# A change to a kernel

A Trainium2 kernel in Tile. Each change is traced through the code before it is run; then its result is given, and at the end why.

## The inputs

From the reference program:

~~~python
D_MODEL = 2048
BATCH = 1
SEQ = 256
DEPTH = 1
HEAD_DIM = 128
ATTN_GROUPS = ((128, 1), (512, 4), (2048, 16))
HEADS_PER_GROUP = 4
N_ATTN_HEADS = HEADS_PER_GROUP * len(ATTN_GROUPS)
ATTN_WIDTH = N_ATTN_HEADS * HEAD_DIM
ATTN_OUT_WIDTH = HEADS_PER_GROUP * HEAD_DIM
ROPE_THETA = 10000.0
POOL_WINDOWS = (2, 4, 8, 16)
POOL_GROUP_DIM = D_MODEL // 8
POOL_WIDTH = len(POOL_WINDOWS) * POOL_GROUP_DIM
N_MEM = 256
MEM_HEADS = 4
MEM_HEAD_DIM = D_MODEL // 8
MEM_WIDTH = MEM_HEADS * MEM_HEAD_DIM
N_BRANCHES = 3
IN_COLS = POOL_WIDTH + 3 * ATTN_WIDTH + MEM_WIDTH + N_BRANCHES * D_MODEL
D_FF = 5632
EPS = 1e-6
NEG = -1e30
kernel_name = "hybrid_gated_pool_dilated_mem_encoder"
_drawn_inputs = setup_inputs
def setup_inputs(seed: int = 0) -> dict:
    key = jax.random.key(seed)
    ks = iter(jax.random.split(key, 32))
    L = DEPTH
    def w(shape, fan_in):
        return jax.random.normal(next(ks), shape, jnp.float32) * fan_in ** -0.5
    def gain(shape):
        return 1.0 + 0.02 * jax.random.normal(next(ks), shape, jnp.float32)
    return {
        "x": jax.random.normal(next(ks), (BATCH, SEQ, D_MODEL), jnp.float32),
        "mem": jax.random.normal(next(ks), (BATCH, N_MEM, D_MODEL), jnp.float32),
        "positions": jnp.broadcast_to(jnp.arange(SEQ, dtype=jnp.int32), (BATCH, SEQ)),
        "ffn1_norm": gain((L, D_MODEL)),
        "ffn1_w_gate": w((L, D_MODEL, D_FF), D_MODEL),
        "ffn1_w_up": w((L, D_MODEL, D_FF), D_MODEL),
        "ffn1_w_down": w((L, D_FF, D_MODEL), D_FF),
        "mix_norm": gain((L, D_MODEL)),
        "w_in": w((L, D_MODEL, IN_COLS), D_MODEL),
        "b_gate": 0.01 * jax.random.normal(next(ks), (L, N_BRANCHES * D_MODEL), jnp.float32),
        "pool_w": w((L, len(POOL_WINDOWS), POOL_GROUP_DIM, POOL_GROUP_DIM), POOL_GROUP_DIM),
        "pool_scale": gain((L, POOL_WIDTH)),
        "mem_norm": gain((L, D_MODEL)),
        "w_mem_kv": w((L, D_MODEL, 2 * MEM_WIDTH), D_MODEL),
        "w_up_pool": w((L, POOL_WIDTH, D_MODEL), POOL_WIDTH),
        "w_up_attn": w((L, ATTN_OUT_WIDTH, D_MODEL), ATTN_OUT_WIDTH),
        "w_up_mem": w((L, MEM_WIDTH, D_MODEL), MEM_WIDTH),
        "w_out": w((L, D_MODEL, D_MODEL), D_MODEL),
        "ffn2_norm": gain((L, D_MODEL)),
        "ffn2_w_gate": w((L, D_MODEL, D_FF), D_MODEL),
        "ffn2_w_up": w((L, D_MODEL, D_FF), D_MODEL),
        "ffn2_w_down": w((L, D_FF, D_MODEL), D_FF),
        "final_norm": gain((D_MODEL,)),
    }
def setup_inputs(seed=0):
    import zlib
    import numpy as np
    out = dict(_drawn_inputs(seed))
    spreads = {}
    factors = {'ffn1_norm': 6.409,
     'mix_norm': 5.801,
     'b_gate': 35.837,
     'pool_scale': 20.088,
     'mem_norm': 35.058,
     'ffn2_norm': 25.261,
     'final_norm': 21.102}
    for name, (base, spread) in spreads.items():
        noise = np.random.default_rng([zlib.crc32(name.encode()), seed]).standard_normal(out[name].shape)
        drawn = base * np.exp(spread * noise) if base else spread * noise
        out[name] = __import__('jax').numpy.asarray(drawn.astype(out[name].dtype))
    for name, factor in factors.items():
        out[name] = (out[name] * factor).astype(out[name].dtype)
    return out
~~~

## The kernel

This version passes the check below. Parts that the changes do not touch are left out, as marked.

~~~python
from contextlib import ExitStack
import numpy as np
import concourse.bass as bass
import concourse.tile as tile
from concourse import mybir
from concourse._compat import with_exitstack
F32 = mybir.dt.float32
F32R = mybir.dt.float32r
BF16 = mybir.dt.bfloat16
I32 = mybir.dt.int32
AF = mybir.ActivationFunctionType
ALU = mybir.AluOpType
AX = mybir.AxisListType
P = 128
S = 256
T = S // P
D = 2048
KB = D // P
DFF = 5632
CW = 512
NCH = D // CW
EPS = 1e-6
NEG = -1e30
HEADS = 4
GROUPS = ((128, 1), (512, 4), (2048, 16))
WINDOWS = (2, 4, 8, 16)
POOLW = 1024
ATTNW = 1536
MEMW = 1024
C_Q = POOLW
C_K = C_Q + ATTNW
C_V = C_K + ATTNW
C_M = C_V + ATTNW
C_G = C_M + MEMW
ROUND = 1.5 * 2.0 ** 23
ROUND_FAR = 1.5 * 2.0 ** 33
WARM = 9
SPREAD = 32
SEVEN = (0, 2, 4, 6)
QUARTERS = {3: (0,), 4: (1,), 5: (2,), 6: (3,)}
STEPS = (0, 1, *sum((((c, c + 1), c + 2) for c in range(9)), ()), (9, 11))
def turn_parts():
    from fractions import Fraction
    pi = Fraction(
        314159265358979323846264338327950288419716939937510582097494459230781640628620899,
        10 ** 80,
    )
    rest = 1 / (2 * pi)
    parts = []
    for bits in (14, 26, 38, 50, 62):
        n = int(rest * 2 ** bits)
        parts.append(float(n) / 2.0 ** bits)
        rest -= Fraction(n, 2 ** bits)
    return parts
@with_exitstack
def tile_encoder_layer(ctx: ExitStack, tc: tile.TileContext, a: dict, out: bass.AP):
    nc = tc.nc
    sb = ctx.enter_context(tc.tile_pool(name="sb", bufs=1))
    ps = ctx.enter_context(tc.tile_pool(name="ps", bufs=1, space=bass.MemoryType.PSUM))
    count = [0]
    def nm(s):
        count[0] += 1
        return f"{s}{count[0]}"
    def slot(shape, dtype=F32, name="slot"):
        return sb.tile(shape, dtype, tag="slot", bufs=14, name=nm(name))
    def lslot():
        return slot([P, 2, 4, S], F32R, "lhs")
    def tmp(shape, name="tmp", dtype=F32):
        return sb.tile(shape, dtype, tag="tmp", bufs=4, name=nm(name))
    def half_tmp(shape, dtype, name):
        return sb.tile(shape, dtype, tag="half", bufs=2, name=nm(name))
    def small(shape, name="sm"):
        return sb.tile(shape, F32, tag="small", bufs=10, name=nm(name))
    def psum(i, shape, name="bank"):
        return ps.tile(shape, F32, tag=f"p{i}", bufs=1, name=nm(name))
    turn = {"acc": 0, "bank": 0}
    def acc_banks(sets=((0, 1), (2, 3))):
        turn["acc"] += 1
        return [psum(i, [P, CW], "acc") for i in sets[turn["acc"] % len(sets)]]
    def bank(shape, among=(4, 5, 6, 7)):
        turn["bank"] += 1
        return psum(among[turn["bank"] % len(among)], shape)
    def split(hi, lo, src, scale=None):
        if scale is None:
            nc.scalar.activation(hi, src, AF.Copy)
            nc.vector.tensor_sub(lo, src, hi.bitcast(F32))
        else:
            nc.scalar.activation(hi, src, AF.Copy, scale=scale)
            nc.vector.scalar_tensor_tensor(lo, src, scale, hi.bitcast(F32), op0=ALU.mult, op1=ALU.subtract)
    def operands():
        return [sb.tile([P, 2, CW], F32R, tag=tag, bufs=4, name=nm(tag)) for tag in ("wh", "wl")]
    def kept(wf, n):
        halves = [operands() for _ in range(2)]
        for i, (wh, wl) in enumerate(halves):
            m = min(2, n - 2 * i)
            split(wh[:, :m], wl[:, :m], wf[:, 2 * i : 2 * i + m])
        return halves
    def weights(w, row, col):
        wf = sb.tile([P, 4, CW], F32, tag="wf", bufs=3, name=nm("wf"))
        nc.sync.dma_start(out=wf, in_=w[col // CW, row // CW].rearrange("p (k c) -> p k c", k=4))
        return kept(wf, 4)
    def pair_weights(w, cols, j, seven, piece=2, beside=()):
        wf = sb.tile([P, 4, CW], F32, tag="wf", bufs=3, name=nm("wf"))
        beside = list(beside)
        halves = [operands() for _ in range(2)] if piece < 2 else None
        for n in range(2):
            block = w[n][cols[n] // CW, j // 2].rearrange("p (k c) -> p k c", k=4)
            for k in range(0, 2, piece):
                if beside:
                    beside.pop(0)()
                r = slice(2 * n + k, 2 * n + k + piece)
                nc.sync.dma_start(out=wf[:, r], in_=block[:, 2 * (j % 2) + k : 2 * (j % 2) + k + piece])
                if piece < 2:
                    wh, wl = halves[n]
                    split(wh[:, k : k + 1], wl[:, k : k + 1], wf[:, r])
        if not seven:
            return halves or kept(wf, 4)
        sums = slot([P, 4, CW], F32, "sums")
        nc.vector.tensor_add(sums[:, 0:2], wf[:, 1:3], wf[:, 3:4].to_broadcast([P, 2, CW]))
        nc.vector.tensor_add(sums[:, 2], sums[:, 0], wf[:, 2])
        nc.vector.tensor_add(sums[:, 3], sums[:, 2], wf[:, 0])
        th, tl = slot([P, 4, CW], F32R, "sumsh"), slot([P, 4, CW], F32R, "sumsl")
        for r in (slice(0, 2), slice(2, 4)):
            nc.scalar.activation(th[:, r], sums[:, r], AF.Copy)
            nc.vector.tensor_sub(tl[:, r], sums[:, r], th[:, r].bitcast(F32))
        return *kept(wf, 3), (th, tl)
    later = []
    pending = set()
    def queue(*work, soon=False):
        later.extend((f, soon) for f in work)
    def pop(ticks):
        due = max([k + 1 for k, (_, soon) in enumerate(later) if soon], default=0)
        n = max(-(-due // ticks), -(-len(later) // SPREAD))
        for _ in range(min(n, len(later))):
            later.pop(0)[0]()
    def flush():
        while later:
            later.pop(0)[0]()
    def gemm(lhs, w, row, col, last=False, sets=((0, 1), (2, 3))):
        parts = acc_banks(sets)
        n = 4 * len(lhs)
        order = []
        for kb in range(0, n, 4):
            order += [[(kb + k, t) for t in range(T)] for k in range(4)]
        if last:
            tail = sum(order[-6:], [])
            order = order[:-6] + [[x for x in tail if x[1] == t] for t in range(T)]
        W = {}
        for pairs in order:
            for kb, t in pairs:
                if kb // 4 not in W:
                    W[kb // 4] = weights(w, row + kb * P, col)
                L = lhs[kb // 4]
                if t == 0 and kb % 4 == 0 and id(L) in pending:
                    flush()
                if t == 0 and kb:
                    pop(n - kb)
                wh, wl = W[kb // 4][kb // 2 % 2]
                k = kb % 4
                hi = L[:, 0, k, t * P : (t + 1) * P]
                lo = L[:, 1, k, t * P : (t + 1) * P]
                nc.tensor.matmul(parts[t], lo, wh[:, k % 2], start=kb == 0, stop=False)
                nc.tensor.matmul(parts[t], hi, wh[:, k % 2], start=False, stop=False)
                nc.tensor.matmul(parts[t], hi, wl[:, k % 2], start=False, stop=kb == n - 1)
        return parts
    SEVEN_PRODUCTS = {
        "q1": (2, 1), "q7": (5, 5), "q5": (4, 4), "q6": (6, 6), "q2": (0, 0), "q4": (1, 7), "q3": (7, 2),
    }
    EIGHT_PRODUCTS = {"q2": (0, 0), "q4": (1, 0), "q3": (0, 1), "q8": (1, 1)}
    BANK = {"q1": 0, "q6": 1, "q7": 2, "q5": 3, "q2": 4, "q4": 5, "q3": 6, "q8": 7}
    def pair_gemm(lhs, w, cols, order, sevens, out, after_seven=(), before=None, pieces=None):
        pop(1)
        Q = {}
        def product(q, lhsh, lhsl, wh, wl, first, final):
            if q not in Q:
                Q[q] = psum(BANK[q], [P, CW], q)
            nc.tensor.matmul(Q[q], lhsl, wh, start=first, stop=False)
            nc.tensor.matmul(Q[q], lhsh, wh, start=False, stop=False)
            nc.tensor.matmul(Q[q], lhsh, wl, start=False, stop=final)
        def block(W, b):
            wh, wl = W[min(b // 2, 2)]
            i = b - 4 if b >= 4 else b % 2
            return wh[:, i], wl[:, i]
        def left_block(j, k, t):
            has, L = lhs[j]
            if has:
                return L[:, 0, 2 * k + t], L[:, 1, 2 * k + t]
            tile, half = L
            tok = slice(t * P, (t + 1) * P)
            return tile[:, 0, 2 * half + k, tok], tile[:, 1, 2 * half + k, tok]
        def steps(j, W):
            if j in sevens:
                L = lhs[j][1]
                for q, (i, b) in SEVEN_PRODUCTS.items():
                    yield q, (L[:, 0, i], L[:, 1, i]), block(W, b)
            else:
                for q, (t, n) in EIGHT_PRODUCTS.items():
                    for k in range(2):
                        yield q, left_block(j, k, t), block(W, 2 * n + k)
        total = {q: 0 for q in BANK}
        for j in order:
            if j in sevens:
                for q in SEVEN_PRODUCTS:
                    total[q] += 1
            else:
                for q in EIGHT_PRODUCTS:
                    total[q] += 2
        uses = {q: 0 for q in BANK}
        left = sum(7 if j in sevens else 8 for j in order)
        for j in order:
            if id(lhs[j]) in pending:
                flush()
            beside = before(j) if before is not None else ()
            W = pair_weights(w, cols, j, j in sevens, pieces(j) if pieces else 2, beside or ())
            for q, left_ops, right_ops in steps(j, W):
                uses[q] += 1
                product(q, *left_ops, *right_ops, uses[q] == 1, uses[q] == total[q])
                left -= 1
                if uses[q] == total[q]:
                    finish(q, Q, out)
                if left:
                    pop(left)
            if j == sevens[-1]:
                queue(*after_seven, soon=True)
    def finish(q, Q, out):
        (c11, c21), (c12, c22) = [[out[n][:, t] for t in range(T)] for n in range(2)]
        if q == "q1":
            nc.scalar.activation(c11, Q["q1"], AF.Copy)
        elif q == "q6":
            Q["v"] = half_tmp([P, CW], F32, "v")
            nc.vector.tensor_sub(Q["v"], Q["q6"], c11)
            nc.vector.tensor_sub(c21, Q["q7"], Q["v"])
            nc.vector.tensor_add(c12, Q["q5"], Q["v"])
            nc.vector.tensor_sub(c22, Q["q5"], c21)
        elif q not in ("q7", "q5"):
            c = {"q2": c11, "q4": c21, "q3": c12, "q8": c22}[q]
            nc.vector.tensor_add(c, Q[q], c)
    one = sb.tile([P, 1], F32, name="one")
    nc.vector.memset(one, 1.0)
    nc.scalar.activation(one, one, AF.Copy)
    idle_in = slot([P, CW], BF16, "idle")
    nc.vector.memset(idle_in, 0.0)
    idle_out = psum(7, [P, CW], "idle")
    for _ in range(WARM):
        nc.tensor.matmul(idle_out, idle_in[:, :P], idle_in, start=True, stop=True)
    gains = sb.tile([P, 4 * KB + 8], F32, name="gains")
    nc.sync.dma_start(out=gains, in_=a["gains"])
    g_ffn1, g_mix, g_mem, g_ffn2 = (gains[:, i * KB : (i + 1) * KB] for i in range(4))
    pool_scale = gains[:, 4 * KB :]
    ident = sb.tile([P, P], F32, name="ident")
    nc.gpsimd.memset(ident, 1.0)
    nc.gpsimd.affine_select(
        out=ident, in_=ident, pattern=[[-1, P]], base=0, channel_multiplier=1, compare_op=ALU.is_equal, fill=0.0
    )
    X = sb.tile([P, T, D], F32, name="X")
    def pair_tiles():
        kept, tiles = [], []
        for j in range(KB // 2):
            if j in SEVEN:
                tiles.append((True, slot([P, 2, 8, P], F32R, "seven")))
            else:
                if len(kept) % 2 == 0:
                    shared = lslot()
                kept.append(j)
                tiles.append((False, (shared, (len(kept) - 1) % 2)))
        return tiles
    def fill_pair(place, src, gain, early=False):
        seven, L = place
        if not seven:
            tile, half = L
            def part(k):
                j = 2 * half + k
                split(tile[:, 0, j], tile[:, 1, j], src()[:, k], gain[:, k : k + 1])
            return [lambda k=k: part(k) for k in range(2)]
        F = tmp([P, 8, P], "blocks")
        def own(k):
            nc.scalar.activation(
                F[:, 2 * k : 2 * k + 2], src()[:, k].rearrange("p (t c) -> p t c", t=T), AF.Copy, scale=gain[:, k : k + 1]
            )
        def sums():
            nc.vector.tensor_sub(F[:, 4], F[:, 3], F[:, 1])
            nc.vector.tensor_sub(F[:, 5], F[:, 2], F[:, 3])
            nc.vector.tensor_sub(F[:, 6], F[:, 2], F[:, 4])
            nc.vector.tensor_sub(F[:, 7], F[:, 0], F[:, 6])
        def parts(r):
            split(L[:, 0, r], L[:, 1, r], F[:, r])
        if early:
            def one(k):
                own(k)
                parts(slice(2 * k, 2 * k + 2))
            return [lambda: one(0), lambda: one(1), sums, lambda: parts(slice(4, 8))]
        return [lambda: own(0), lambda: own(1), sums, lambda: parts(slice(0, 8))]
    def turn_steps(src, half, among, then):
        state = {}
        def one(k, t):
            if not state:
                state["b"] = bank([P, 2, S], among)
            c = (2 * half + k) * P
            nc.tensor.transpose(state["b"][:, k, t * P : (t + 1) * P], src[:, t, c : c + P], ident)
        return [lambda k=k, t=t: one(k, t) for k in range(2) for t in range(T)] + then(lambda: state["b"])
    def turned_lhs(src, among, gain=None):
        L = lslot()
        pending.add(id(L))
        def then(half):
            def part(b, k=slice(0, 2)):
                r = slice(2 * half + k.start, 2 * half + k.stop)
                split(L[:, 0, r], L[:, 1, r], b()[:, k], None if gain is None else gain[:, r])
                if half and k.stop == 2:
                    pending.discard(id(L))
            if gain is None:
                return lambda b: [lambda: part(b)]
            return lambda b: [lambda k=k: part(b, slice(k, k + 1)) for k in range(2)]
        return L, [f for half in range(2) for f in turn_steps(src, half, among, then(half))]
    def turned_pairs(places, n, src, among, gain):
        pieces = []
        for half in range(2):
            place = places[2 * n + half]
            pending.add(id(place))
            g = gain[:, 2 * half : 2 * half + 2]
            pieces += turn_steps(src, half, among, lambda b, place=place, g=g: fill_pair(place, b, g))
            pieces.append(lambda place=place: pending.discard(id(place)))
        return pieces
    def turn_pieces(dst, src):
        to = dst.rearrange("p k (t i c) -> p t k i c", t=T, c=32)
        frm = src.rearrange("p t (k j c) -> p t k j c", j=4, c=32)
        def piece(i):
            for j in range(4):
                nc.vector.transpose(to[32 * j : 32 * j + 32, :, :, i], frm[32 * i : 32 * i + 32, :, :, j])
        return [lambda i=i: piece(i) for i in range(4)]
    def transposed(src, gain=None):
        L = lslot()
        pending.add(id(L))
        y = tmp([P, 4, S], "turned")
        def split_piece(half):
            r = slice(2 * half, 2 * half + 2)
            if gain is None:
                split(L[:, 0, r], L[:, 1, r], y[:, r])
            else:
                for j in range(2 * half, 2 * half + 2):
                    split(L[:, 0, j], L[:, 1, j], y[:, j], gain[:, j : j + 1])
            if half:
                pending.discard(id(L))
        queue(*turn_pieces(y, src))
        queue(*(lambda half=half: split_piece(half) for half in range(2)))
        return L
    def sumsq(ssq, t, n, src):
        junk = half_tmp([P, CW], BF16, "junk")
        nc.scalar.activation(junk, src, AF.Square, accum_out=ssq[:, t, n : n + 1])
    def rstd_tile(nt=T):
        return sb.tile([P, nt], F32, tag="rstd", bufs=4, name=nm("rstd"))
    def rstd_of(ssq, nt=T, r=None):
        if r is None:
            r = rstd_tile(nt)
        v, q = small([P, nt]), small([P, nt])
        nc.vector.reduce_sum(v, ssq, axis=AX.X)
        nc.vector.tensor_scalar(v, v, 1.0 / D, EPS, op0=ALU.mult, op1=ALU.add)
        nc.scalar.activation(q, v, AF.Sqrt)
        nc.vector.reciprocal(r, q)
        nc.vector.tensor_mul(q, r, r)
        nc.vector.tensor_mul(q, q, v)
        nc.vector.tensor_scalar(q, q, -0.5, 1.5, op0=ALU.mult, op1=ALU.add)
        nc.vector.tensor_mul(r, r, q)
        return r
    def late_rstd(ssq):
        r = rstd_tile()
        queue(lambda: rstd_of(ssq, r=r))
        return r
    def ssq_tile():
        return sb.tile([P, T, NCH], F32, tag="ssq", bufs=2, name=nm("ssq"))
    lhs1 = pair_tiles()
    ssq1 = ssq_tile()
    rstd1 = []
    xts = []
    def load_x(j):
        if j % 4 == 0:
            xts.append(slot([P, 8, S], F32, "xt"))
        xt = xts[-1][:, 2 * (j % 4) : 2 * (j % 4) + 2]
        step = 1 if j == 0 else 2
        fill = fill_pair(lhs1[j], lambda: xt, g_ffn1[:, 2 * j : 2 * j + 2], early=j == 0)
        def part(k):
            nc.sync.dma_start(out=xt[:, k : k + step], in_=a["xT"][:, 2 * j + k : 2 * j + k + step, :])
            for f in fill[:1] if step == 1 else fill:
                f()
            del fill[:1]
            if step == 1 and k == 1:
                queue(*fill)
        def rows(q):
            t, half = q // 2, slice((q % 2) * D // 2, (q % 2 + 1) * D // 2)
            nc.sync.dma_start(out=X[:, t, half], in_=a["x"][t * P : (t + 1) * P, half])
            def squares():
                for n in (2 * (q % 2), 2 * (q % 2) + 1):
                    sumsq(ssq1, t, n, X[:, t, n * CW : (n + 1) * CW])
            queue(squares)
        pieces = [lambda k=k: part(k) for k in range(0, 2, step)]
        return pieces + [lambda q=q: rows(q) for q in QUARTERS.get(j, ())]
    def ffn(lhs, rstd, w_gate, w_up, w_down, after_chunk, operand=None, first=None, side={}):
        hT = {}
        turns = []
        def up(c, after_down, before_down):
            nonlocal turns
            opening = c == 0 and first is not None
            kw = dict(before=first, pieces=lambda j: 1 if j == 0 else 2) if opening else {}
            g, u = tmp([P, T, CW], "gate"), tmp([P, T, CW], "up")
            sevens = SEVEN[-1:] if c == 0 else SEVEN[2::2] if c == 1 else SEVEN
            order = (1, 0, 3, 2, 5, 4, 6, 7) if after_down else range(KB // 2)
            pair_gemm(lhs, (w_gate, w_up), (c * CW, c * CW), order, sevens, (g, u), turns, **kw)
            if opening:
                queue(lambda: rstd.append(rstd_of(ssq1)), soon=True)
            def silu(t):
                nc.scalar.activation(g[:, t], g[:, t], AF.Silu, scale=rstd[0][:, t : t + 1])
            def product(t):
                nc.vector.scalar_tensor_tensor(
                    u[:, t], u[:, t], rstd[0][:, t : t + 1], g[:, t], op0=ALU.mult, op1=ALU.mult
                )
            queue(*(lambda t=t, f=f: f(t) for t in range(T) for f in (silu, product)), soon=True)
            hT[c], turns = turned_lhs(u, (4, 5) if before_down else (0, 1))
            if before_down:
                queue(*turns)
                turns = []
        def down(chunks, pieces, final):
            operands = [hT.pop(c) for c in range(*chunks)]
            for n in range(NCH):
                if pieces:
                    queue(*pieces[n], soon=True)
                acc = gemm(operands, w_down, chunks[0] * CW, n * CW, last=final and n == NCH - 1 and first is None)
                def residual(t, n=n, acc=acc):
                    xs = X[:, t, n * CW : (n + 1) * CW]
                    nc.vector.scalar_tensor_tensor(xs, acc[t], 0.5, xs, op0=ALU.mult, op1=ALU.add)
                    if final:
                        after_chunk(n, t)
                queue(*(lambda t=t, f=residual: f(t) for t in range(T)), soon=True)
                if final and operand is not None:
                    operand(n)
        for i, step in enumerate(STEPS):
            if isinstance(step, int):
                up(step, i > 0 and not isinstance(STEPS[i - 1], int), not isinstance(STEPS[i + 1], int))
            else:
                down(step, side.get(i, ()), i == len(STEPS) - 1)
    rope = sb.tile([P, T, 2, P], F32, name="rope")
    H = 64
    def rope_pieces():
        freq = tmp([P, H], "freq")
        pos_i = sb.tile([P, T], I32, name="pos_i")
        pos = small([P, T], "pos")
        work = slot([P, 14, T * H], F32, "angle")
        hi_r = slot([P, T * H], F32R, "hi_r")
        whole = slot([P, 10, T * H], F32, "whole")
        ang, hi, lo, acc = work[:, 10], work[:, 11], work[:, 12], work[:, 13]
        prod = work[:, :10]
        def load():
            nc.sync.dma_start(out=freq, in_=a["freq"])
            nc.sync.dma_start(out=pos_i, in_=a["positions"])
        def angles():
            nc.vector.tensor_copy(pos, pos_i)
            for t in range(T):
                nc.vector.tensor_scalar(ang[:, t * H : (t + 1) * H], freq, pos[:, t : t + 1], None, op0=ALU.mult)
            nc.vector.tensor_copy(hi_r, ang)
            nc.vector.tensor_copy(hi, hi_r.bitcast(F32))
            nc.vector.tensor_sub(lo, ang, hi)
            for i, part in enumerate(turn_parts()):
                nc.vector.tensor_scalar(work[:, i], lo, part, None, op0=ALU.mult)
                nc.vector.tensor_scalar(work[:, 5 + i], hi, part, None, op0=ALU.mult)
        def within(m):
            nc.vector.tensor_scalar(whole, prod, m, -m, op0=ALU.add, op1=ALU.add)
            nc.vector.tensor_sub(prod, prod, whole)
        def wrap(x):
            nc.vector.tensor_scalar(whole[:, 0], x, ROUND, -ROUND, op0=ALU.add, op1=ALU.add)
            nc.vector.tensor_sub(x, x, whole[:, 0])
        def total():
            nc.vector.tensor_add(acc, work[:, 4], work[:, 9])
            wrap(acc)
            for i in (3, 8, 2, 7, 1, 6, 0, 5):
                nc.vector.tensor_add(acc, acc, work[:, i])
                wrap(acc)
        def tables():
            quarter = ang
            nc.vector.tensor_scalar_add(quarter, acc, 0.25)
            wrap(quarter)
            scale = float(np.float32(2 * np.pi))
            for t in range(T):
                c, s = quarter[:, t * H : (t + 1) * H], acc[:, t * H : (t + 1) * H]
                nc.scalar.activation(rope[:, t, 0, :H], c, AF.Sin, scale=scale)
                nc.scalar.activation(rope[:, t, 0, H:], c, AF.Sin, scale=scale)
                nc.scalar.activation(rope[:, t, 1, :H], s, AF.Sin, scale=-scale)
                nc.scalar.activation(rope[:, t, 1, H:], s, AF.Sin, scale=scale)
        return [load, angles, lambda: within(ROUND_FAR), lambda: within(ROUND), total, tables]
    mem_lhs_in = []
    mem_rstd = []
    def mem_pieces():
        ssq = ssq_tile()
        rows, columns = {}, {}
        def load(t=None, n=None):
            if t is not None:
                rows[t] = slot([P, D], F32, "mem")
                nc.sync.dma_start(out=rows[t], in_=a["mem"][t * P : (t + 1) * P, :])
            else:
                columns[n] = tmp([P, 4, S], "xt")
                nc.sync.dma_start(out=columns[n], in_=a["memT"][:, 4 * n : 4 * n + 4, :])
        def squares(t, n):
            sumsq(ssq, t, n, rows[t][:, n * CW : (n + 1) * CW])
            if (t, n) == (T - 1, NCH - 1):
                mem_rstd.append(rstd_of(ssq))
        def operand(n, k):
            if k == 0:
                mem_lhs_in.append(lslot())
            L, j = mem_lhs_in[n], 4 * n + k
            split(L[:, 0, k], L[:, 1, k], columns[n][:, k], g_mem[:, j : j + 1])
        def operands(n):
            return [lambda k=k: operand(n, k) for k in range(4)]
        def all_squares(t):
            return [lambda n=n: squares(t, n) for n in range(NCH)]
        return [
            [lambda: load(n=0), lambda: load(t=0)],
            [lambda: load(n=1), lambda: load(t=1), *operands(0), *all_squares(0)],
            [lambda: load(n=2), lambda: load(n=3), *operands(1), *all_squares(1)],
            [*operands(2), *operands(3)],
        ]
    def side_work():
        return {len(STEPS) - 1: mem_pieces()}
    lhs_mix = []
    ssq2 = ssq_tile()
    def after1(n, t):
        src = X[:, :, n * CW : (n + 1) * CW]
        sumsq(ssq2, t, n, src[:, t])
    def operand1(n):
        src = X[:, :, n * CW : (n + 1) * CW]
        L, pieces = turned_lhs(src, (4, 5, 6, 7), g_mix[:, 4 * n : 4 * n + 4])
        lhs_mix.append(L)
        queue(*[lambda: None] * 2, *pieces, soon=True)
    ffn(
        lhs1, rstd1, a["ffn1_w_gate"], a["ffn1_w_up"], a["ffn1_w_down"], after1,
        operand1, first=load_x, side=side_work(),
    )
    rstd2 = late_rstd(ssq2)
    def scaled_copy(dst, acc, r):
        def copy(t):
            nc.scalar.activation(dst[:, t], acc[t], AF.Copy, scale=r[:, t : t + 1])
        queue(*(lambda t=t: copy(t) for t in range(T)), soon=True)
    def scaled_split(dst, acc, r):
        def part(t):
            split(dst[:, 0, t], dst[:, 1, t], acc[t], r[:, t : t + 1])
        queue(*(lambda t=t: part(t) for t in range(T)), soon=True)
    w_in = a["w_in"]
    mem_lhs = [lslot() for _ in range(2)]
    THREE = ((1, 0), (0, 0), (0, 1))
    def mem_head(qT, kT, v, h, L):
        state = {}
        def scores():
            b = bank([P, T, S])
            for t in range(T):
                for db in range(2):
                    j = 2 * h + db
                    for x, y in THREE:
                        nc.tensor.matmul(
                            b[:, t], qT[:, x, j, t * P : (t + 1) * P], kT[:, y, j],
                            start=db == 0 and x == 1, stop=db == 1 and y == 1,
                        )
            mx, den = small([P, T]), small([P, T])
            scale = 256 ** -0.5
            nc.vector.reduce_max(mx, b, axis=AX.X)
            nc.vector.tensor_scalar(mx, mx, -scale, None, op0=ALU.mult)
            p = half_tmp([P, T, S], F32, "pm")
            for t in range(T):
                nc.scalar.activation(
                    p[:, t], b[:, t], AF.Exp, bias=mx[:, t : t + 1], scale=scale, accum_out=den[:, t : t + 1]
                )
            nc.vector.reciprocal(den, den)
# ... lines 568 to 570 left out
        def turn(mb, t):
            if mb == t == 0:
                state["y"] = bank([P, 2, S])
            nc.tensor.transpose(
                state["y"][:, mb, t * P : (t + 1) * P], state["p"][:, t, mb * P : (mb + 1) * P], ident
            )
        def parts():
            pT = state["pT"] = tmp([P, 2, 2, S], "pTs", F32R)
            split(pT[:, 0], pT[:, 1], state["y"])
        def values(db):
            if db == 0:
                state["b"] = bank([P, 2, S])
            c = h * 2 * P + db * P
            for mb in range(2):
                for x, z in THREE:
                    nc.tensor.matmul(
                        state["b"][:, db], v[:, x, mb, c : c + P], state["pT"][:, z, mb],
                        start=mb == 0 and x == 1, stop=mb == 1 and z == 1,
                    )
        def result(L):
            j = 2 * h
            split(L[:, 0, j : j + 2], L[:, 1, j : j + 2], state["b"])
        turns = [lambda mb=mb, t=t: turn(mb, t) for t in range(T) for mb in range(2)]
        return [scores], [*turns, parts], [lambda: values(0), lambda: values(1), lambda L=L: result(L)]
    for n in range(2):
        acc = gemm(mem_lhs_in, a["w_mem_kv"], 0, n * CW)
# ... lines 597 to 599 left out
        acc = gemm(mem_lhs_in, a["w_mem_kv"], 0, MEMW + n * CW)
        v = slot([P, 2, T, CW], F32R, "vm")
        scaled_split(v, acc, mem_rstd[0])
        acc = gemm(lhs_mix, w_in, 0, C_M + n * CW)
# ... lines 604 to 610 left out
        queue(lambda n=n: pending.discard(id(mem_lhs[n])))
# ... lines 612 to 614 left out
    def convert_band(g):
        nc.scalar.activation(band[:, g : g + 2], band_f[:, g : g + 2], AF.Copy)
    queue(*(lambda g=g: convert_band(g) for g in (0, 2)))
    pool_lhs = [lslot(), lslot()]
    def pooling(n, u):
# ... lines 620 to 642 left out
        L = pool_lhs[n]
# ... lines 644 to 660 left out
        acc = gemm(lhs_mix, w_in, 0, n * CW)
        u = slot([P, 2, T, CW], F32R, "u")
        scaled_split(u, acc, rstd2)
        queue(lambda n=n, u=u: pooling(n, u))
        queue(lambda n=n: pending.discard(id(pool_lhs[n])))
    merged = [slot([P, T, 2 * CW], F32, "merged") for _ in range(2)]
    def merged_chunk(n):
        return merged[n // 2][:, :, (n % 2) * CW : (n % 2 + 1) * CW]
    def gated(i, n, lhs, w_up, first, beside=None):
        bg = half_tmp([P, CW], F32, "bg")
        nc.sync.dma_start(
            out=bg, in_=a["b_gate"][:, i * D + n * CW : i * D + (n + 1) * CW].partition_broadcast(P)
        )
        acc = gemm(lhs_mix, w_in, 0, C_G + i * D + n * CW)
        g = tmp([P, T, CW], "gate")
        def gate(t, acc=acc):
            nc.vector.scalar_tensor_tensor(
                g[:, t], acc[t], rstd2[:, t : t + 1], bg, op0=ALU.mult, op1=ALU.add
            )
            nc.scalar.activation(g[:, t], g[:, t], AF.Sigmoid)
# ... lines 681 to 685 left out
        def merge(t):
            if first:
                nc.vector.tensor_mul(m[:, t], y[t], g[:, t])
            else:
                nc.vector.tensor_mul(g[:, t], y[t], g[:, t])
                nc.vector.tensor_add(m[:, t], m[:, t], g[:, t])
# ... lines 692 to 697 left out
    def scale_rope():
        for t in range(T):
            nc.vector.tensor_scalar(rope[:, t], rope[:, t], rstd2[:, t : t + 1], None, op0=ALU.mult)
# ... lines 701 to 727 left out
        acc = gemm(lhs_mix, w_in, 0, C_V + g * CW)
# ... lines 729 to 743 left out
        scale = 128 ** -0.5
# ... lines 745 to 754 left out
    def turned_scores(state):
        def one(k, t):
            if k == t == 0:
                state["pT"] = tmp([P, 4, S], "pT")
            if k % 2 == t == 0:
                state["b"] = bank([P, 2, S])
            nc.tensor.transpose(
                state["b"][:, k % 2, t * P : (t + 1) * P], state["p"][:, t, k * P : (k + 1) * P], ident
            )
        def copy(k):
            nc.scalar.activation(state["pT"][:, k : k + 2], state["b"], AF.Copy)
        return [
            f for k in (0, 2)
            for f in [lambda i=i, t=t: one(i, t) for i in (k, k + 1) for t in range(T)] + [lambda k=k: copy(k)]
        ]
    def mix_values(h, pT):
        b = bank([P, S])
        cols = slice(h * P, (h + 1) * P)
        for mb in range(T):
            nc.tensor.matmul(b, values[0][:, mb, cols], pT[:, mb], start=mb == 0, stop=False)
        for g in (1, 2):
            for t in range(T):
                blk = slice(t * P, (t + 1) * P)
                nc.tensor.matmul(
                    b[:, blk], values[g][:, t, cols], pT[:, 1 + g, blk], start=False, stop=g == 2 and t == T - 1
                )
        split(attn_lhs[0][:, 0, h], attn_lhs[0][:, 1, h], b)
    for n in range(NCH):
        state = {}
        queue(lambda h=n, state=state: scores(h, state))
        queue(*[lambda: None] * 5, *turned_scores(state))
        gated(2, n, mem_lhs, a["w_up_mem"], False, lambda h=n, state=state: mix_values(h, state["pT"]))
    pending.add(id(attn_lhs[0]))
    queue(lambda: pending.discard(id(attn_lhs[0])))
    merged_lhs = []
    for n in range(NCH):
        gated(1, n, attn_lhs, a["w_up_attn"], False)
        merged_lhs.append(transposed(merged_chunk(n)))
    lhs3 = pair_tiles()
    ssq3 = ssq_tile()
    for n in range(NCH):
        acc = gemm(merged_lhs, a["w_out"], 0, n * CW)
        xs = X[:, :, n * CW : (n + 1) * CW]
        def residual(t, n=n, acc=acc, xs=xs):
            nc.vector.tensor_add(xs[:, t], acc[t], xs[:, t])
            sumsq(ssq3, t, n, xs[:, t])
        queue(*(lambda t=t, f=residual: f(t) for t in range(T)), soon=True)
        queue(*turned_pairs(lhs3, n, xs, (4, 5, 6, 7) if n < NCH - 1 else (0, 1), g_ffn2[:, 4 * n : 4 * n + 4]), soon=n < NCH - 1)
    rstd3 = late_rstd(ssq3)
    ssq4 = ssq_tile()
    gains4 = []
    XG = []
    def after2(n, t):
        c = slice(n * CW, (n + 1) * CW)
        if n == 0 and t == 0:
            gains4.append(slot([P, D], F32, "gf"))
            XG.extend(slot([P, D], F32, "xg") for _ in range(T))
            nc.sync.dma_start(out=gains4[0], in_=a["final_norm"].partition_broadcast(P))
        gf = gains4[0]
        sumsq(ssq4, t, n, X[:, t, c])
        nc.vector.tensor_mul(XG[t][:, c], X[:, t, c], gf[:, c])
        if n == 2 and t == T - 1:
            nc.scalar.activation(one, ssq4[:, 0, :1], AF.Sqrt)
        if n == NCH - 1:
            r = rstd_of(ssq4[:, t : t + 1], 1)
            rows = slice(t * P, (t + 1) * P)
            for c0, c1, c2 in ((0, 640, 1024), (1024, 1664, 2048)):
                nc.vector.tensor_scalar(XG[t][:, c0:c1], XG[t][:, c0:c1], r, None, op0=ALU.mult)
                nc.scalar.activation(XG[t][:, c1:c2], XG[t][:, c1:c2], AF.Copy, scale=r)
                (nc.scalar if c0 else nc.sync).dma_start(out=out[rows, c0:c2], in_=XG[t][:, c0:c2])
    ffn(lhs3, [rstd3], a["ffn2_w_gate"], a["ffn2_w_up"], a["ffn2_w_down"], after2)
    flush()
_MATRICES = [
# ... lines 828 to 830 left out
def _token_order():
    r = np.arange(16).reshape(4, 4).T.reshape(-1)
    return (r[:, None] + 16 * np.arange(S // 16)).reshape(-1)
def _constants():
# ... lines 835 to 841 left out
    for w in WINDOWS:
        lo, hi = np.clip(i - w // 2, 0, S), np.clip(i + w // 2 + 1, 0, S)
        inside = (i[:, None] >= lo) & (i[:, None] < hi)
        bands.append(inside - (hi - lo) * np.eye(S))
        counts.append(hi - lo)
    band = np.stack(bands).astype(np.float32).reshape(4, T, P, S).transpose(2, 0, 1, 3)
    inv = np.float32(1) / np.stack(counts).astype(np.float32)
# ... lines 849 to 855 left out
def kernel(**inputs):
# ... lines 857 to 859 left out
    order = _token_order()
    x = i["x"][0][order]
    def columns(v):
        return v.reshape(-1, P).T
    def blocks(v):
        return v.reshape(S, KB, P).transpose(2, 1, 0)
    def tiles(w):
        k, n = w.shape
        w = w.reshape(k // CW, 4, P, n // CW, CW).transpose(3, 0, 2, 1, 4)
        return w.reshape(n // CW, k // CW, P, 4 * CW)
# ... lines 870 to 887 left out
    args = {
        k[3:]: nc.dram_tensor(k, v.shape, mybir.dt.from_np(v.dtype), kind="ExternalInput").ap()
        for k, v in arrays.items()
    }
    out = nc.dram_tensor("out", (S, D), F32, kind="ExternalOutput").ap()
# ... lines 893 to 899 left out
~~~

## The check

Each version is built for the chip and then run in the instruction-level simulator with its race detector on. The run must end, and the outputs must be finite and agree with the reference within bounds. A version can fail by a data race, a semaphore race, a deadlock, NaN or inf, wrong values, a read of memory that it has not written, or a refusal by the build. The simulator fills memory that was never written with NaN and refuses most reads of bytes that still belong to an earlier tile. Tile gives a tile its slot at its first write; tiles of one tag take their slots in the order in which the code first writes them, while other ready work may be reordered; a deadlock over slots is found when the kernel is built. The race detector takes semaphore waits and drains, with what follows from them, as order. Queue order serves between TensorE's matmuls and transposes, except in the row-tile case below; on another engine it does not order a compute instruction's write after an earlier compute instruction's read, whatever the distance. It also counts as data races, when nothing orders them, two engines on one PSUM bank and 32-partition quadrant, reads included; two matmuls from different row tiles of one tiling mode into one bank and quadrant; and two Pool instructions in which different Q7 cores both read or both write the same 16 partitions, the cores being counted from each operand's start partition. A wait on an engine's compute instruction covers its earlier compute instructions. Most reads of SBUF or PSUM bytes last written under another tensor's name are refused, padding included.

## Change 1, to the kernel above

~~~diff
--- before.py
+++ after.py
@@ -36,9 +36,10 @@
 ROUND_FAR = 1.5 * 2.0 ** 33
 WARM = 9
 SPREAD = 32
-SEVEN = (0, 2, 4, 6)
+SEVEN = (1, 3, 4, 6, 7)
 QUARTERS = {3: (0,), 4: (1,), 5: (2,), 6: (3,)}
-STEPS = (0, 1, *sum((((c, c + 1), c + 2) for c in range(9)), ()), (9, 11))
+HID = DFF // CW
+BETWEEN = 4
 def turn_parts():
     from fractions import Fraction
     pi = Fraction(
@@ -57,6 +58,7 @@
     nc = tc.nc
     sb = ctx.enter_context(tc.tile_pool(name="sb", bufs=1))
     ps = ctx.enter_context(tc.tile_pool(name="ps", bufs=1, space=bass.MemoryType.PSUM))
+    dr = ctx.enter_context(tc.tile_pool(name="dr", bufs=1, space=bass.MemoryType.DRAM))
     count = [0]
     def nm(s):
         count[0] += 1
@@ -88,7 +90,7 @@
             nc.scalar.activation(hi, src, AF.Copy, scale=scale)
             nc.vector.scalar_tensor_tensor(lo, src, scale, hi.bitcast(F32), op0=ALU.mult, op1=ALU.subtract)
     def operands():
-        return [sb.tile([P, 2, CW], F32R, tag=tag, bufs=4, name=nm(tag)) for tag in ("wh", "wl")]
+        return [sb.tile([P, 2, CW], F32R, tag=tag, bufs=6, name=nm(tag)) for tag in ("wh", "wl")]
     def kept(wf, n):
         halves = [operands() for _ in range(2)]
         for i, (wh, wl) in enumerate(halves):
@@ -168,7 +170,7 @@
     }
     EIGHT_PRODUCTS = {"q2": (0, 0), "q4": (1, 0), "q3": (0, 1), "q8": (1, 1)}
     BANK = {"q1": 0, "q6": 1, "q7": 2, "q5": 3, "q2": 4, "q4": 5, "q3": 6, "q8": 7}
-    def pair_gemm(lhs, w, cols, order, sevens, out, after_seven=(), before=None, pieces=None):
+    def pair_gemm(lhs, w, cols, order, sevens, out, after_seven=(), before=None, pieces=None, between=()):
         pop(1)
         Q = {}
         def product(q, lhsh, lhsl, wh, wl, first, final):
@@ -207,6 +209,9 @@
                     total[q] += 2
         uses = {q: 0 for q in BANK}
         left = sum(7 if j in sevens else 8 for j in order)
+        done = 0
+        between = list(between)
+        places = [BETWEEN + (7 * len(sevens) - 1 - BETWEEN) * i // max(1, len(between) - 1) for i in range(len(between))]
         for j in order:
             if id(lhs[j]) in pending:
                 flush()
@@ -218,6 +223,10 @@
                 left -= 1
                 if uses[q] == total[q]:
                     finish(q, Q, out)
+                done += 1
+                while places and done >= places[0]:
+                    places.pop(0)
+                    between.pop(0)()
                 if left:
                     pop(left)
             if j == sevens[-1]:
@@ -252,7 +261,7 @@
     nc.gpsimd.affine_select(
         out=ident, in_=ident, pattern=[[-1, P]], base=0, channel_multiplier=1, compare_op=ALU.is_equal, fill=0.0
     )
-    X = sb.tile([P, T, D], F32, name="X")
+    XD = [[dr.tile([P, CW], F32, name=f"x{n}{t}") for t in range(T)] for n in range(NCH)]
     def pair_tiles():
         kept, tiles = [], []
         for j in range(KB // 2):
@@ -371,6 +380,7 @@
     ssq1 = ssq_tile()
     rstd1 = []
     xts = []
+    rows_of = []
     def load_x(j):
         if j % 4 == 0:
             xts.append(slot([P, 8, S], F32, "xt"))
@@ -386,24 +396,35 @@
                 queue(*fill)
         def rows(q):
             t, half = q // 2, slice((q % 2) * D // 2, (q % 2 + 1) * D // 2)
-            nc.sync.dma_start(out=X[:, t, half], in_=a["x"][t * P : (t + 1) * P, half])
+            if q % 2 == 0:
+                rows_of.append(slot([P, D], F32, "x"))
+            X = rows_of[t]
+            nc.sync.dma_start(out=X[:, half], in_=a["x"][t * P : (t + 1) * P, half])
             def squares():
                 for n in (2 * (q % 2), 2 * (q % 2) + 1):
-                    sumsq(ssq1, t, n, X[:, t, n * CW : (n + 1) * CW])
+                    sumsq(ssq1, t, n, X[:, n * CW : (n + 1) * CW])
+                    nc.gpsimd.dma_start(out=XD[n][t], in_=X[:, n * CW : (n + 1) * CW])
             queue(squares)
         pieces = [lambda k=k: part(k) for k in range(0, 2, step)]
         return pieces + [lambda q=q: rows(q) for q in QUARTERS.get(j, ())]
-    def ffn(lhs, rstd, w_gate, w_up, w_down, after_chunk, operand=None, first=None, side={}):
+    def x_chunk(n):
+        xs = tmp([P, T, CW], "xs")
+        for t in range(T):
+            nc.sync.dma_start(out=xs[:, t], in_=XD[n][t])
+        return xs
+    def ffn(lhs, rstd, w_gate, w_up, w_down, after_chunk, operand=None, first=None, side=()):
         hT = {}
         turns = []
-        def up(c, after_down, before_down):
+        def up(c):
             nonlocal turns
             opening = c == 0 and first is not None
             kw = dict(before=first, pieces=lambda j: 1 if j == 0 else 2) if opening else {}
             g, u = tmp([P, T, CW], "gate"), tmp([P, T, CW], "up")
-            sevens = SEVEN[-1:] if c == 0 else SEVEN[2::2] if c == 1 else SEVEN
-            order = (1, 0, 3, 2, 5, 4, 6, 7) if after_down else range(KB // 2)
-            pair_gemm(lhs, (w_gate, w_up), (c * CW, c * CW), order, sevens, (g, u), turns, **kw)
+            sevens = SEVEN[-1:] if c == 0 else SEVEN[2:] if c == 1 else SEVEN
+            order = [j for j in range(KB // 2) if j not in sevens]
+            order = order + list(sevens) if c == 0 else list(sevens) + order
+            between = down_pieces(c - 2) if c > 1 else ()
+            pair_gemm(lhs, (w_gate, w_up), (c * CW, c * CW), order, sevens, (g, u), turns, between=between, **kw)
             if opening:
                 queue(lambda: rstd.append(rstd_of(ssq1)), soon=True)
             def silu(t):
@@ -413,29 +434,41 @@
                     u[:, t], u[:, t], rstd[0][:, t : t + 1], g[:, t], op0=ALU.mult, op1=ALU.mult
                 )
             queue(*(lambda t=t, f=f: f(t) for t in range(T) for f in (silu, product)), soon=True)
-            hT[c], turns = turned_lhs(u, (4, 5) if before_down else (0, 1))
-            if before_down:
+            hT[c], turns = turned_lhs(u, (0, 1) if c < HID - 1 else (4, 5))
+            if c == HID - 1:
                 queue(*turns)
-                turns = []
-        def down(chunks, pieces, final):
-            operands = [hT.pop(c) for c in range(*chunks)]
-            for n in range(NCH):
-                if pieces:
-                    queue(*pieces[n], soon=True)
-                acc = gemm(operands, w_down, chunks[0] * CW, n * CW, last=final and n == NCH - 1 and first is None)
-                def residual(t, n=n, acc=acc):
-                    xs = X[:, t, n * CW : (n + 1) * CW]
-                    nc.vector.scalar_tensor_tensor(xs, acc[t], 0.5, xs, op0=ALU.mult, op1=ALU.add)
-                    if final:
-                        after_chunk(n, t)
-                queue(*(lambda t=t, f=residual: f(t) for t in range(T)), soon=True)
-                if final and operand is not None:
-                    operand(n)
-        for i, step in enumerate(STEPS):
-            if isinstance(step, int):
-                up(step, i > 0 and not isinstance(STEPS[i - 1], int), not isinstance(STEPS[i + 1], int))
-            else:
-                down(step, side.get(i, ()), i == len(STEPS) - 1)
+        def down_pieces(c):
+            L = hT.pop(c)
+            W = {}
+            def piece(n, t):
+                if t == 0:
+                    W[n] = weights(w_down, c * CW, n * CW)
+                b = psum(7, [P, CW], "down")
+                for k in range(4):
+                    wh, wl = W[n][k // 2]
+                    hi = L[:, 0, k, t * P : (t + 1) * P]
+                    lo = L[:, 1, k, t * P : (t + 1) * P]
+                    nc.tensor.matmul(b, lo, wh[:, k % 2], start=k == 0, stop=False)
+                    nc.tensor.matmul(b, hi, wh[:, k % 2], start=False, stop=False)
+                    nc.tensor.matmul(b, hi, wl[:, k % 2], start=False, stop=k == 3)
+                y = half_tmp([P, CW], F32, "y")
+                nc.scalar.activation(y, b, AF.Copy, scale=0.5)
+                nc.gpsimd.dma_start(out=XD[n][t], in_=y, accum_op=ALU.add)
+            return [lambda n=n, t=t: piece(n, t) for n in range(NCH) for t in range(T)]
+        for c in range(HID):
+            up(c)
+        operands = [hT.pop(c) for c in (HID - 2, HID - 1)]
+        for n in range(NCH):
+            if side:
+                queue(*side[n], soon=True)
+            xs = x_chunk(n)
+            acc = gemm(operands, w_down, (HID - 2) * CW, n * CW, last=n == NCH - 1 and first is None)
+            def residual(t, n=n, acc=acc, xs=xs):
+                nc.vector.scalar_tensor_tensor(xs[:, t], acc[t], 0.5, xs[:, t], op0=ALU.mult, op1=ALU.add)
+                after_chunk(n, t, xs)
+            queue(*(lambda t=t, f=residual: f(t) for t in range(T)), soon=True)
+            if operand is not None:
+                operand(n, xs)
     rope = sb.tile([P, T, 2, P], F32, name="rope")
     H = 64
     def rope_pieces():
@@ -515,21 +548,18 @@
             [lambda: load(n=2), lambda: load(n=3), *operands(1), *all_squares(1)],
             [*operands(2), *operands(3)],
         ]
-    def side_work():
-        return {len(STEPS) - 1: mem_pieces()}
     lhs_mix = []
     ssq2 = ssq_tile()
-    def after1(n, t):
-        src = X[:, :, n * CW : (n + 1) * CW]
-        sumsq(ssq2, t, n, src[:, t])
-    def operand1(n):
-        src = X[:, :, n * CW : (n + 1) * CW]
+    def after1(n, t, xs):
+        nc.gpsimd.dma_start(out=XD[n][t], in_=xs[:, t])
+        sumsq(ssq2, t, n, xs[:, t])
+    def operand1(n, src):
         L, pieces = turned_lhs(src, (4, 5, 6, 7), g_mix[:, 4 * n : 4 * n + 4])
         lhs_mix.append(L)
         queue(*[lambda: None] * 2, *pieces, soon=True)
     ffn(
         lhs1, rstd1, a["ffn1_w_gate"], a["ffn1_w_up"], a["ffn1_w_down"], after1,
-        operand1, first=load_x, side=side_work(),
+        operand1, first=load_x, side=mem_pieces(),
     )
     rstd2 = late_rstd(ssq2)
     def scaled_copy(dst, acc, r):
@@ -793,10 +823,11 @@
     lhs3 = pair_tiles()
     ssq3 = ssq_tile()
     for n in range(NCH):
+        xs = x_chunk(n)
         acc = gemm(merged_lhs, a["w_out"], 0, n * CW)
-        xs = X[:, :, n * CW : (n + 1) * CW]
         def residual(t, n=n, acc=acc, xs=xs):
             nc.vector.tensor_add(xs[:, t], acc[t], xs[:, t])
+            nc.gpsimd.dma_start(out=XD[n][t], in_=xs[:, t])
             sumsq(ssq3, t, n, xs[:, t])
         queue(*(lambda t=t, f=residual: f(t) for t in range(T)), soon=True)
         queue(*turned_pairs(lhs3, n, xs, (4, 5, 6, 7) if n < NCH - 1 else (0, 1), g_ffn2[:, 4 * n : 4 * n + 4]), soon=n < NCH - 1)
@@ -804,15 +835,15 @@
     ssq4 = ssq_tile()
     gains4 = []
     XG = []
-    def after2(n, t):
+    def after2(n, t, xs):
         c = slice(n * CW, (n + 1) * CW)
         if n == 0 and t == 0:
             gains4.append(slot([P, D], F32, "gf"))
             XG.extend(slot([P, D], F32, "xg") for _ in range(T))
             nc.sync.dma_start(out=gains4[0], in_=a["final_norm"].partition_broadcast(P))
         gf = gains4[0]
-        sumsq(ssq4, t, n, X[:, t, c])
-        nc.vector.tensor_mul(XG[t][:, c], X[:, t, c], gf[:, c])
+        sumsq(ssq4, t, n, xs[:, t])
+        nc.vector.tensor_mul(XG[t][:, c], xs[:, t], gf[:, c])
         if n == 2 and t == T - 1:
             nc.scalar.activation(one, ssq4[:, 0, :1], AF.Sqrt)
         if n == NCH - 1:
~~~

### Trace

1. The hunks in order.
   - Constants: `SEVEN = (1, 3, 4, 6, 7)`; `STEPS` goes, `HID` = 11 and `BETWEEN = 4` come in.
   - A DRAM pool `dr`; tags `wh` and `wl` go from 4 to 6 buffers.
   - `pair_gemm`: calls the `between` pieces at step counts in `places`.
   - `X` (SBUF) is replaced by `XD[n][t]`, eight DRAM tiles.
   - `load_x`: rows land in two `slot` tiles, then are copied to `XD` from the Pool queue.
   - `x_chunk`: reads `XD` into a `tmp` tile.
   - `up`: new `sevens` and `order`; transposes in banks 0, 1, or in 4, 5 for the last chunk.
   - `down_pieces`: bank 7, a `half` tile, an accumulating DMA into `XD`; a shorter tail loop.
   - `after1`, `operand1`, the `w_out` loop and `after2` take `xs`.

2. Space. `X` gave back 2 × 2048 × 4 = 16,384 bytes per partition. Each `wh` or `wl` buffer is 2 × 512 × 4 = 4,096 bytes; two more of each cost 16,384. The SBUF total is unchanged and DRAM tiles take none.

3. `slot` counts. `pair_tiles` now makes 5 seven tiles plus 2 shared ones for the three pairs 0, 2, 5: seven slots, against six before. During chunk 0 the others are idle_in, two `xt`, two rows tiles and the three sums tiles. When pair 7's sums are written, idle_in and the first `xt` have had their last readers issued, so 7 + 1 + 2 + 3 = 13 of 14. In a middle chunk: 7, hT[c-2], hT[c-1] and 3 sums = 12. No slot cycle shows.

4. Bank 7. For c ≥ 2, `order = list(sevens) + order`, so 35 seven steps come first. `places` is 4 + 30·i // 7 for i = 0..7: 4, 8, 12, 16, 21, 25, 29, 34. All lie below 35. `BANK["q8"]` is 7, and q8 is absent from `SEVEN_PRODUCTS`, so `Q["q8"]` is first written at step 36 or later. Is a down piece ever interleaved with an open q8 group? No; `done >= places[0]` empties the list by step 34. The preceding chunk's q8 was read by its `tensor_add` before, and tag p7 with one buffer makes the writes follow that read. Closed.

5. Transposes in banks 0 and 1. They are queued at `if j == sevens[-1]`. For c ≥ 1 the totals of q1, q6, q7, q5 are complete there, and their `finish` reads are issued. `pop(left)` with left = 1 drains the soon entries, so hT[c-1] is complete before chunk c+1 pops it in `down_pieces`. Closed.

6. DRAM order. `squares` fills `XD[n][t]` with the first DMA, and `pop(left)` within chunk 0 issues those entries, before the first accumulate in chunk 2. Accumulate after write, and accumulate before `x_chunk`'s read, are accesses to one Tile tile each, which Tile tracks. The Trainium skill ties accumulating DMAs to the GpSimd queue, and `nc.gpsimd.dma_start(... accum_op=ALU.add)` is on it. Closed.

7. `tmp` in the tail. Four buffers carry xs and `columns`. At n = 2: xs1, col1, xs2 are live; xs1 is freed by the queue entries ahead of col3's load. At n = 3: xs2, col2, col3, xs3 make four. No excess.

8. The order in which `finish` runs. In `finish`, the q6 branch first writes c21, c12 and c22, while q1 writes c11; the last branch reads: `nc.vector.tensor_add(c, Q[q], c)`, with `"q8": c22`. So q8 must close after q6. The question: does every new `order` keep that?
   - c ≥ 2: sevens 1, 3, 4, 6, 7 first, then 0, 2, 5. q6 closes at step 32, q8 at the end. Kept.
   - c = 1: `SEVEN[2:]` = (4, 6, 7) first, then 0, 1, 2, 3, 5. q6 closes within step 21; q8 last. Kept.
   - c = 0: `sevens = SEVEN[-1:]` = (7,), and `order + list(sevens)` gives 0, 1, 2, 3, 4, 5, 6, 7. All seven eights come first.

9. Chunk 0 by hand. `total`: q1, q7, q5, q6 = 1 each; q2, q4, q3 = 7 × 2 + 1 = 15; q8 = 14. Pair 0 brings uses["q8"] to 2, pair 3 to 8, pair 6 to 14. At pair 6's last step uses equals total, and `finish("q8", ...)` issues `tensor_add(c22, Q["q8"], c22)` with c22 = `u[:, 1]`. Who wrote u before? `out` is `(g, u)`, two fresh `tmp` tiles; no q1 or q6 product exists yet, since pair 7 is the only seven. Nobody has written u.

10. Could the earlier code have had the same order? There the last of SEVEN was 6 and the order was 0..7, so pair 7 was an eight and carried q8's fourteenth use after q6 had closed at pair 6. The change moved the single seven to the end and removed that cover.

11. What the read meets. u takes its slot at this very instruction, its first write. Earlier `tmp` tiles are the "blocks" of pairs 1, 3, 4 and 6, four buffers in all, so u follows into a slot that a blocks tile held, or into bytes never written. Either way the source operand reads bytes u never had written. At pair 7, q6's branch then runs `tensor_sub(c22, Q["q5"], c21)`, which overwrites c22, so q8's contribution to chunk 0 would be lost as well, a wrong-value fault behind the first.

12. Weighing. The banks, slots and DRAM traffic of the deliberate part close. The read of `u[:, 1]` before any write in chunk 0 is fixed by program order and independent of scheduling, and it comes at the start of the kernel. The lost q8 sum lies later and is hidden by the refused read. The forecast is a failure by a read of bytes not written under that tile's name.

Verdict before the run: it reads memory that it has not written, or goes out of bounds (chance of passing: 3 in 100).

### Result

The version read memory that it had not written, or went out of bounds.

~~~text
RuntimeError: Attempt to read data for sbuf tensor up14_103 (id: 22) accessed memory that's potentially conflicting with
  - blocks25_156 (line 71, id: 29)
~~~

## Trying a fix

Steps 9 and 11 found it: `up14_103` (id 22) is `u`, read by q8's `tensor_add` over bytes of `blocks25_156` (id 29), a pair's blocks tile. Chunk 0 needs an eight after its seven; placing pair 7 before pair 6 keeps both the seven and the load order.

~~~diff
--- before.py
+++ after.py
@@ -423,5 +423,5 @@
             sevens = SEVEN[-1:] if c == 0 else SEVEN[2:] if c == 1 else SEVEN
             order = [j for j in range(KB // 2) if j not in sevens]
-            order = order + list(sevens) if c == 0 else list(sevens) + order
+            order = order[:-1] + list(sevens) + order[-1:] if c == 0 else list(sevens) + order
             between = down_pieces(c - 2) if c > 1 else ()
             pair_gemm(lhs, (w_gate, w_up), (c * CW, c * CW), order, sevens, (g, u), turns, between=between, **kw)
~~~

Chunk 0 runs 0 to 5, 7, 6 in both FFNs: q6 writes c22 at pair 7, and q8 closes at pair 6. `load_x(7)` still finds the second `xt`, made at pair 4. Slots peak at 14 once `idle_in` and the first `xt` are free to go. Banks 0 and 1 are flushed before pair 7 opens them. The remaining risk is a fault in the DRAM traffic that the early stop hid; a pass is likelier. Chance of passing: 77 in 100.

The patched version passed the check.

The run confirms that closing q8 after q6 removes the refused read; the patched version was not run on a chip. The patch cures the fault and keeps the sevens, but gives up loading in pair order. "keeps both the seven and the load order" is half wrong: `load_x(7)` now precedes `load_x(6)`. "Slots peak at 14" is wrong: with those two free, the count is 7 + 1 + 2 + 3 = 13.

## Why change 1 failed

The deciding rule is the check's refusal to read bytes last written under another tile's name. q8 adds into c22 in place, so q6's branch has to write c22 first. Before the change, chunk 0's single seven was pair 6, and pair 7, an eight, closed q8 afterwards.

A chip would be harmed by the code's own arithmetic: pair 7's `tensor_sub` overwrites c22, so q8's sum is lost (not run).

The trace in hindsight. The forecast was right, by the true cause. Steps 8 and 9 decided it.

Step 11 has one false alternative, "or into bytes never written": its own four blocks tiles fill the four `tmp` buffers, so u must follow one of them, as the message shows.

Step 10 holds. The second fault in step 11, the lost q8 sum, is absent from the patched version, where q8 closes after q6. That version's pass also bears out, in the simulator, the closed doubts on bank 7 and the DRAM accumulation.

To carry over. When a change reorders partial products whose finishing steps update one output tile in place, work out for every chunk, the special first one included, which sum closes first and whether its target has already been written.
